# A change to a kernel

A Trainium2 kernel in Tile. Each change is traced through the code before it is run; then its result is given, and at the end why.

## The inputs

From the reference program:

~~~python
D_MODEL = 1024
BATCH = 1
SEQ = 1024
DEPTH = 2
N_MIXERS = 2
N_A_LAYERS = (DEPTH + 1) // 2
N_B_LAYERS = DEPTH // 2
RMS_EPS = 1e-6
LRU_WIDTH = D_MODEL
LRU_HEADS = 4
LRU_BLOCK = LRU_WIDTH // LRU_HEADS
CONV_WIDTH = 4
LRU_C = 8.0
RWKV_HEAD = 64
RWKV_HEADS = D_MODEL // RWKV_HEAD
DECAY_LORA = 64
AAA_LORA = 64
GATE_LORA = 128
RWKV_GN_EPS = 64e-5
MEM_LEN = 256
MEM_HEADS = 4
MEM_HEAD_DIM = D_MODEL // MEM_HEADS
D_FF = 4 * D_MODEL
kernel_name = "hybrid_rglru_rwkv7_memxattn"
~~~

The reference program's inputs, by name, type and shape:

~~~text
x: float32 [1, 1024, 1024]
mem: float32 [1, 256, 1024]
ln_gains: float32 [2, 6, 1024]
mem_norm: float32 [1024]
a_conv_w: float32 [1, 4, 1024]
a_conv_b: float32 [1, 1024]
a_w_in: float32 [1, 1024, 2048]
a_b_in: float32 [1, 2048]
a_gate_w: float32 [1, 2, 4, 256, 256]
a_gate_b: float32 [1, 2, 4, 256]
a_lambda: float32 [1, 1024]
a_w_out: float32 [1, 1024, 1024]
a_b_out: float32 [1, 1024]
b_mu: float32 [1, 6, 1024]
b_w_rkv: float32 [1, 3, 1024, 1024]
b_w0: float32 [1, 1024]
b_w1: float32 [1, 1024, 64]
b_w2: float32 [1, 64, 1024]
b_a0: float32 [1, 1024]
b_a1: float32 [1, 1024, 64]
b_a2: float32 [1, 64, 1024]
b_g1: float32 [1, 1024, 128]
b_g2: float32 [1, 128, 1024]
b_k_k: float32 [1, 1024]
b_k_a: float32 [1, 1024]
b_r_k: float32 [1, 16, 64]
b_gn_g: float32 [1, 1024]
b_gn_b: float32 [1, 1024]
b_w_o: float32 [1, 1024, 1024]
c_w_q: float32 [2, 1024, 1024]
c_w_kv: float32 [2, 1024, 2048]
c_w_o: float32 [2, 1024, 1024]
m_w_up: float32 [2, 1024, 4096]
m_w_down: float32 [2, 4096, 1024]
~~~

## The kernel

This version passes the check below. Parts that the changes do not touch are left out, as marked.

~~~python
from contextlib import ExitStack
import concourse.bass as bass
import concourse.tile as tile
from concourse import mybir
from concourse.masks import make_identity
F32 = mybir.dt.float32
F32R = mybir.dt.float32r
AF = mybir.ActivationFunctionType
ALU = mybir.AluOpType
AX = mybir.AxisListType
# ... lines 11 to 22 stand in the diff
class Nothing:
    def __getattr__(self, name):
        return self
    def __getitem__(self, key):
        return self
    def __call__(self, *a, **k):
        return self
    def __iter__(self):
        return iter([self, self])
class Net:
    def __init__(self, ctx, tc, I, plan=None):
# ... lines 34 to 40 stand in the diff
        self.n = 0
        if self.rec:
            self.tc = self.nc = self.ctx = Nothing()
            ctx = tc = Nothing()
        else:
            self.tc, self.nc, self.ctx = tc, tc.nc, ctx
        self.cpool = ctx.enter_context(tc.tile_pool(name="cp", bufs=1))
        self.up = ctx.enter_context(tc.tile_pool(name="up", bufs=1))
        self.zp = ctx.enter_context(tc.tile_pool(name="zp", bufs=1))
        self.sp = ctx.enter_context(tc.tile_pool(name="sp", bufs=24))
        self.pstack = None
        self.psum_layout(4, 0)
# ... lines 53 to 59 left out
        self.mem = [self.unit() for _ in range(2)]
        for i, t in enumerate(self.mem):
# ... lines 62 to 71 left out
    def unit(self, dt=F32, tag="u"):
        return self.up.tile([128, 1024], dt, name=self.nm(tag), tag=tag, bufs=BUFS[tag])
    def half_big(self, shape, dt=F32):
        return self.zp.tile([128] + shape, dt, name=self.nm("z"), tag="z", bufs=2)
    def big(self, shape=(8, 512)):
        return [self.half_big(list(shape)) for _ in range(2)]
    def small(self, n=4):
        return self.sp.tile([128, 4], F32, name=self.nm("s"), tag="s")[:, :n]
    def psum_layout(self, two, one):
        if self.rec:
            self.pp = self.pq = Nothing()
            return
        if self.pstack is not None:
            self.pstack.close()
        self.pstack = self.ctx.enter_context(ExitStack())
        pool = lambda n, b: self.pstack.enter_context(self.tc.tile_pool(name=self.nm(n), bufs=b, space=PSUM))
        self.pp = pool("pp", two) if two else None
        self.pq = pool("pq", one) if one else None
    def psum(self):
        return self.pp.tile([128, 1024], F32, name=self.nm("p"), tag="p")
    def bank(self):
        return self.pq.tile([128, 512], F32, name=self.nm("q"), tag="q")
    def dram(self, shape, dt=F32):
        n = self.nm("d")
        return self.dp.tile(shape, dt, name=n, tag=n)
    def cols(self):
        nc, I = self.nc, self.I
        self.col_rows = rows = []
# ... lines 100 to 102 left out
        def add(name, ap, n):
            nonlocal pos
            rows.append((ap.rearrange("a (k p) -> (a k) p", p=128), pos, n * 8))
            self.coli[name] = pos
            pos += n * 8
# ... lines 108 to 123 left out
    def cols_fill(self, queue, upto):
# ... lines 125 to 132 left out
        p = self.part()
# ... lines 134 to 144 left out
        return t
    def split(self, src, h=None, l=None, view=None, eng=None):
        h = self.unit(F32R) if h is None else h
        l = self.unit(F32R) if l is None else l
        hv, lv = (h, l) if view is None else (view(h), view(l))
        self.nc.scalar.copy(hv, src)
        (eng or self.nc.vector).tensor_tensor(lv, src, hv, ALU.subtract)
        return h, l
    def load(self, desc):
# ... lines 154 to 168 stand in the diff
                f = (2 * desc[2] + i) * 128
                dma(t.rearrange("p (k f) -> p k f", f=128), w[:, f:f + 128].rearrange("(k p) f -> p k f", p=128))
            return two
        raw = self.unit()
        if kind == "f":
            dma(raw.rearrange("p (k f) -> p k f", f=128), w.rearrange("(k p) f -> p k f", p=128))
        elif kind == "k":
            n = 128 // len(w)
            for i, r in enumerate(w):
                dma(raw[i * n:i * n + n], r)
        elif kind == "g":
            for g in range(2):
                dma(raw[:, g * 512:g * 512 + 512].rearrange("p (k j) -> p k j", k=2),
                    w[g].rearrange("(k p) j -> p k j", p=128))
        elif kind == "v":
            dma(raw.rearrange("p (k f) -> p k f", f=256), w.rearrange("(k p) f -> p k f", p=128))
        return raw
# ... lines 186 to 192 stand in the diff
        while self.within(i, self.loaded, self.depth + self.ahead):
            self.raws[self.loaded] = self.load(self.plan[self.loaded])
            self.loaded += 1
            self.advance(i)
# ... lines 197 to 203 stand in the diff
            raw = self.raws.pop(j)
            kind = self.plan[j][0]
# ... lines 206 to 215 stand in the diff
    def part(self):
        return self.bank() if self.pq is not None else self.psum()[:, 0:512]
    def wf(self, w, f):
        return self.take(("f", w[:, f * 128:f * 128 + 128]))
    def wk(self, rows):
        return self.take(("k", rows if isinstance(rows, list) else [rows]))
    def mm3(self, o, a, b, first, last, **kw):
        ah, al = a
        bh, bl = b
        mm = self.nc.tensor.matmul
        mm(o, ah, bh, start=first, stop=False, **kw)
        mm(o, ah, bl, start=False, stop=False, **kw)
        mm(o, al, bh, start=False, stop=last, **kw)
    def rstd(self, src, junk, n=D, eps=EPS, ss=None):
        nc = self.nc
        if ss is None:
            ss = self.small(1)
            nc.scalar.activation(junk, src, AF.Square, accum_out=ss)
# ... lines 234 to 243 left out
    def half(self, n=512, tiles=None):
        m = 1024 // n
        c = KT // m
        tiles = [self.unit(F32R) for _ in range(2 * c)] if tiles is None else tiles
        h, l = tiles[:c], tiles[c:]
        at = lambda t, k: t[k // m][:, (k % m) * n:(k % m) * n + n]
        return [(at(h, k), at(l, k)) for k in range(KT)]
    def transpose_in(self, xs, g, raw=None, dst=None):
        nc = self.nc
        n = 128 * len(xs)
        dst = self.half(n) if dst is None else dst
        for k in range(KT):
            if k % 2 == 0:
                p = self.psum()
            o = p[:, (k % 2) * 512:(k % 2) * 512 + n]
            for i, x in enumerate(xs):
                nc.tensor.transpose(o[:, i * 128:i * 128 + 128], x[:, k * 128:k * 128 + 128], self.ident)
            gc = self.colt[:, g + k:g + k + 1]
            h, l = dst[k]
            nc.scalar.activation(h, o, AF.Copy, scale=gc)
            if raw is not None:
                nc.scalar.activation(raw(k), o, AF.Copy, scale=gc)
                nc.gpsimd.tensor_tensor(l, raw(k), h, ALU.subtract)
            else:
                nc.vector.scalar_tensor_tensor(l, o, gc, h, ALU.mult, ALU.subtract)
        return dst
    def combine_in(self, xs, hf, g, B):
        nc = self.nc
        raw = B.setdefault("raw", {})
        for k in range(KT):
            if k % 2 == 0:
                t = raw[hf, k // 2] = self.unit()
                pair = self.psum()
            o = slice((k % 2) * 512, (k % 2) * 512 + 512)
            p = pair[:, o]
            for i, x in enumerate(xs):
                nc.tensor.transpose(p[:, i * 128:i * 128 + 128], x[:, k * 128:k * 128 + 128], self.ident)
            nc.scalar.activation(t[:, o], p, AF.Copy, scale=self.colt[:, g + k:g + k + 1])
        def parts(name, ts, big=False):
            if big:
                z = self.half_big([4, 1024], F32R)
                st = [z[:, i, :] for i in range(4)]
            else:
                st = [self.unit(F32R) for _ in range(4)]
            for i, t in enumerate(ts):
                self.split(t, st[i], st[2 + i])
            at = lambda o, k: st[o + k // 2][:, (k % 2) * 512:(k % 2) * 512 + 512]
            B[name] = [(at(0, k), at(2, k)) for k in range(4)]
        r = lambda h, j: [raw[h, 2 * j + i] for i in range(2)]
        if hf == 0:
            parts("b11", r(0, 0), True)
            parts("b21", r(0, 1), True)
            return
        b11, b21, b12, b22 = r(0, 0), r(0, 1), r(1, 0), r(1, 1)
        for i in range(2):
            nc.vector.tensor_sub(b11[i], b12[i], b11[i])
            nc.gpsimd.tensor_tensor(b12[i], b22[i], b12[i], ALU.subtract)
        t1, t3 = b11, b12
        parts("t1", t1)
        t2 = [self.unit() for _ in range(2)]
        for i in range(2):
            nc.vector.tensor_sub(t2[i], b22[i], t1[i])
            nc.gpsimd.tensor_tensor(b21[i], b21[i], t2[i], ALU.subtract)
        parts("t2", t2)
        parts("t3", t3)
        parts("b22", b22)
        parts("t4", b21)
        del B["raw"]
    def combine_w(self, two, first):
        nc = self.nc
        f0, f1 = two
        a, b = slice(0, 512), slice(512, 1024)
        s, t = self.unit(), self.unit()
        sub = lambda o, x, y: nc.gpsimd.tensor_tensor(o, x, y, ALU.subtract)
        nc.gpsimd.tensor_tensor(s[:, a], f1[:, a], f1[:, b], ALU.add)
        sub(s[:, b], s[:, a], f0[:, a])
        sub(t[:, a], f0[:, a], f1[:, a])
        sub(t[:, b], f0[:, b], s[:, b])
        sh, sl = self.split(s)
        th, tl = self.split(t)
        u = self.unit(F32R)
        self.split(f1[:, b], u[:, a], u[:, b])
        h, l = first
# ... lines 327 to 350 stand in the diff
            ks = slice(k * 128, k * 128 + 128)
            self.mm3(o, (h[:, ks], l[:, ks]), b[k], first and k == 0, last and k == 3, skip_group_check=True)
    def cphase(self, w, n, B, func, evac, ahead=2):
        nc = self.nc
        a, b = slice(0, 512), slice(512, 1024)
        st = {}
        def begin(i):
            two, first = self.take(("w", w, i))
            h, l = first
            x, z = [self.psum()[:, a] for _ in range(2)]
            c0, c1 = self.unit(), self.unit()
            self.product(x, (h[:, a], l[:, a]), B["b11"], True, False)
            nc.scalar.copy(c0[:, a], x)
            self.product(z, (h[:, b], l[:, b]), B["b21"], True, True)
            nc.vector.tensor_add(c0[:, a], c0[:, a], z)
            st[i] = x, c0, c1, two, first
        def finish(i):
            x, c0, c1, two, first = st[i]
            st[i] = x, [], c0, c1, self.combine_w(two, first)
        def p6(x, y, c0, c1, A):
            self.product(x, A["s2"], B["t2"], False, False)
            nc.scalar.copy(c0[:, b], x)
        def p5(x, y, c0, c1, A):
            y.append(self.psum()[:, a])
            self.product(y[0], A["s1"], B["t1"], True, False)
            nc.scalar.copy(c1[:, b], y[0])
        def p7(x, y, c0, c1, A):
            self.product(x, A["s3"], B["t3"], False, False)
            nc.vector.tensor_add(c1[:, b], c1[:, b], x)
        def p3(x, y, c0, c1, A):
            self.product(y[0], A["s4"], B["b22"], False, True)
            nc.vector.tensor_add(c0[:, b], c0[:, b], y[0])
        def p4(x, y, c0, c1, A):
            self.product(x, A["a22"], B["t4"], False, True)
            nc.scalar.activation(c1[:, a], x, func)
        def end(i):
            c0, c1 = st.pop(i)[2:4]
            nc.scalar.activation(c0, c0, func)
            nc.scalar.activation(c1[:, b], c1[:, b], func)
            behind.append(evac(i, c0, c1))
        behind = []
# ... lines 392 to 414 stand in the diff
            ws = [self.wf(w, f) for f in pair]
            ps = [self.psum() for _ in pair]
            for hf in range(2):
                for (wh, wl), p in zip(ws, ps):
                    for k in range(KT):
                        ks = slice(k * 128, k * 128 + 128)
                        s = slice(hf * 512, hf * 512 + 512)
                        self.mm3(p[:, s], (wh[:, ks], wl[:, ks]), x[hf][k],
                                 k == 0, k == KT - 1)
                        if hf and self.between:
                            self.between.pop(0)()
                self.catch_up()
            for f, p in zip(pair, ps):
                evac(f, p)
    def tile_of(self, z):
        return lambda tt: z[tt // 4][:, :, (tt % 4) * 128:(tt % 4) * 128 + 128]
    def tphase(self, rows, z, post):
        zs = {}
        def zsplit(tt):
            if tt < 8:
                zs[tt] = self.split(z(tt), view=lambda t: t.rearrange("p (k t) -> p k t", t=128))
        zsplit(0)
        ws = [self.wk(r) for r in rows]
        zsplit(1)
        for tt in range(8):
            zsplit(tt + 2)
            zh, zl = zs.pop(tt)
            p = self.psum()
            for k in range(KT):
                ks = slice(k * 128, k * 128 + 128)
                wh, wl = ws[k]
                for n in range(2):
                    s = slice(n * 512, n * 512 + 512)
                    self.mm3(p[:, s], (zh[:, ks], zl[:, ks]), (wh[:, s], wl[:, s]), k == 0, k == KT - 1)
            post(tt, p)
    def catch_up(self):
        while self.later:
            self.later.pop(0)()
    def tail(self, grow, xsrc, xdst, nextg, raw=None, last=False, combine=False):
        nc = self.nc
# ... lines 455 to 460 stand in the diff
            xt.append(self.transpose_in(xs, nextg, None if raw is None else (lambda k: raw[hf][:, k, :])))
        todo, held = {}, {}
        def fetch(tt):
            if tt < 8 and tt not in held:
                held[tt] = self.unit()
                nc.sync.dma_start(held[tt], xsrc[tt * 128:tt * 128 + 128, :])
        def first(tt, src, ss):
            o = self.unit()
            r = self.rstd(src, o, ss=ss)
            for n in range(1 + FETCH[last]):
                fetch(tt + n)
            x = held[tt]
            def second():
                if last and tt >= HALVES:
                    for n in range(2):
                        s = slice(n * 512, n * 512 + 512)
                        y = self.unit()
                        nc.vector.scalar_tensor_tensor(y[:, s], src[:, s], r, gb[:, s], ALU.mult, ALU.mult)
                        nc.vector.tensor_add(y[:, s], y[:, s], x[:, s])
                        (nc.sync, nc.scalar)[n].dma_start(xdst[tt * 128:tt * 128 + 128, s], y[:, s])
                    return
                nc.vector.scalar_tensor_tensor(o, src, r, gb, ALU.mult, ALU.mult)
                nc.vector.tensor_add(x, o, x)
                nc.sync.dma_start(xdst[tt * 128:tt * 128 + 128, :], x)
                if last:
                    return
                rn = self.rstd(x, o)
                def third():
                    nc.vector.tensor_scalar(o, x, rn, None, ALU.mult)
                    st["xs"].append(o)
                    if tt % 4 == 3:
                        self.later.append(lambda xs=st["xs"]: turn(xs, tt // 4))
                        st["xs"] = []
                todo[tt, 2] = third
            todo[tt, 1] = second
# ... lines 496 to 502 stand in the diff
    def head(self, x, g, raw=None, beside=(0, 0)):
        xt = []
        ts = [self.unit() for _ in range(8)]
        for i, t in enumerate(ts):
            self.nc.sync.dma_start(t, x[i * 128:i * 128 + 128, :])
        for hf in range(2):
            xs = [self.prenorm_tile(t) for t in ts[hf * 4:hf * 4 + 4]]
            self.memkv(0, beside[hf])
            xt.append(self.transpose_in(xs, g, None if raw is None else (lambda k: raw[hf][:, k, :])))
        return xt
    def lncol(self, layer, i):
        return self.coli["ln"] + (layer * 6 + i) * 8
# ... lines 515 to 529 left out
    def rglru(self, xt, post):
        nc, I = self.nc, self.I
# ... lines 532 to 536 left out
        def u_head(hd):
            def evac(f, p):
# ... lines 539 to 546 left out
                conv[k] = (c, *self.split(c))
            self.fphase(w_in, [8 + 2 * hd, 9 + 2 * hd], xt, evac)
        def g_head(hd):
            wh, wl = self.take(("g", I["a_gate_w"][0, :, hd]))
            for j in range(2):
                k = 2 * hd + j
                t = []
                for g in range(2):
                    p = self.psum()
                    for hf in range(2):
                        s = slice(hf * 512, hf * 512 + 512)
                        for i in range(2):
                            o = (g * 2 + i) * 256 + j * 128
                            _, ch, cl = conv[2 * hd + i]
                            self.mm3(p[:, s], (wh[:, o:o + 128], wl[:, o:o + 128]), (ch[:, s], cl[:, s]), i == 0, i == 1)
                    y = self.unit()
                    nc.scalar.activation(y, p, AF.Tanh, bias=self.gbh[:, g * 8 + k:g * 8 + k + 1], scale=0.5)
                    t.append(y)
                t1, t2 = t
# ... lines 566 to 568 left out
                nc.scalar.activation(q, t1, AF.Exp, bias=sn, scale=sn)
                nc.scalar.activation(t1, t1, AF.Tanh, bias=sc, scale=sc)
                a = self.unit()
                nc.vector.scalar_tensor_tensor(a, q, 1.0, t1, ALU.add, ALU.mult)
                nc.vector.tensor_scalar(a, a, -1.0, 1.0, ALU.mult, ALU.add)
                nc.scalar.activation(t1, t1, AF.Sqrt, scale=0.25)
                nc.vector.scalar_tensor_tensor(t1, q, 1.0, t1, ALU.add, ALU.mult)
                nc.vector.scalar_tensor_tensor(t1, t2, 1.0, t1, ALU.add, ALU.mult)
                nc.vector.tensor_mul(t1, t1, conv[k][0])
                h = self.unit()
                nc.vector.tensor_tensor_scan(h, a, t1, 0.0, ALU.mult, ALU.add)
                hs[k] = h
        ys = {}
        def y_tiles(fs):
# ... lines 583 to 586 left out
            self.fphase(w_in, fs, xt, evac)
# ... lines 588 to 601 left out
        def post_b(tt, p):
            t = self.unit()
            nc.vector.tensor_add(t, p, bb)
            post(tt, t)
        w = I["a_w_out"][0]
        self.tphase([w[k * 128:k * 128 + 128, :] for k in range(KT)], self.tile_of(z), post_b)
    def memory(self):
        nc, I = self.nc, self.I
        ts = self.mem
        self.mtd = self.dram([4, 128, 1024])
        self.kvd = [self.dram([8, 128, 512]) for _ in range(2)]
        self.kv_done = [0, 0]
        self.kv_store = None
        tiles = [self.unit(F32R) for _ in range(4)]
        self.mt = self.half(256, tiles)
        self.transpose_in([self.prenorm_tile(t) for t in ts], self.coli["mem_norm"], dst=self.mt)
        self.mt_tiles = tiles
    def memory_out(self):
        for i, t in enumerate(self.mt_tiles):
            self.pin(self.nc.sync.dma_start(self.mtd[i], t.bitcast(F32)))
    def memory_again(self):
        tiles = [self.unit(F32R) for _ in range(4)]
        for i, t in enumerate(tiles):
            self.nc.gpsimd.dma_start(t, self.mtd[i])
        self.mt = self.half(256, tiles)
    def memkv(self, layer, n):
        nc, w = self.nc, self.I["c_w_kv"][layer]
        for i in range(self.kv_done[layer], self.kv_done[layer] + n):
            p = self.part()
            for j in range(2):
                if i < 4:
                    f = 2 * i + j
                    wh, wl = self.wf(w, f)
                    for k in range(KT):
                        ks = slice(k * 128, k * 128 + 128)
                        self.mm3(p[:, j * 256:j * 256 + 256], (wh[:, ks], wl[:, ks]), self.mt[k], k == 0, k == KT - 1)
                else:
                    c = 1024 + (i - 4) * 256
                    wh, wl = self.take(("v", w[j * 512:j * 512 + 512, c:c + 256]))
                    for k in range(4):
                        ks = slice(k * 256, k * 256 + 256)
                        h, l = self.mt[j * 4 + k]
                        for m in range(2):
                            ms = slice(m * 128, m * 128 + 128)
                            self.mm3(p[:, m * 256:m * 256 + 256], (h[:, ms], l[:, ms]), (wh[:, ks], wl[:, ks]),
                                     j + k + m == 0, j == 1 and k == 3 and m == 1)
            t = self.unit()
            nc.scalar.copy(t[:, 0:512], p)
            self.kv_flush()
            self.kv_store = self.kvd[layer][i], t
        self.kv_done[layer] += n
    def kv_flush(self):
        if self.kv_store is not None:
# ... lines 655 to 657 left out
    def kv_load(self, layer):
        nc = self.nc
        kt, vt = [], []
        for q in range(2):
            t = self.unit()
            for e in range(2):
                nc.sync.dma_start(t[:, e * 512:e * 512 + 512], self.kvd[layer][2 * q + e])
            kt.append(t)
        for m in range(2):
            t = self.unit()
            nc.sync.dma_start(t.rearrange("p (b c) -> p b c", c=256),
                              self.kvd[layer][4:8, :, m * 256:m * 256 + 256].rearrange("b p c -> p b c"))
            vt.append(t)
        return kt, vt
    def xattn(self, layer, xt, post):
        nc, I = self.nc, self.I
        q = {}
        def evac(f, p):
            q[f] = self.split(p)
        if layer == 0:
            self.memkv(1, 8)
        self.kv_flush()
        kt, vt = self.kv_load(layer)
        self.fphase(I["c_w_q"][layer], list(range(8)), xt, evac)
        kt, vt = [[self.split(t) for t in x] for x in (kt, vt)]
        z = self.big()
        def scores(hd, hf):
            p = self.psum()
            for i in range(4):
                tt = hf * 4 + i
                ts = slice(tt * 128, tt * 128 + 128)
                for j in range(2):
# ... lines 690 to 693 left out
                    self.mm3(p[:, i * 256:i * 256 + 256], (qh[:, ts], ql[:, ts]), (kh[:, ks], kl[:, ks]), j == 0, j == 1)
# ... lines 695 to 699 left out
            for i in range(4):
                s = slice(i * 256, i * 256 + 256)
                nc.scalar.activation(e[:, s], p[:, s], AF.Exp, bias=mx[:, i:i + 1], scale=1.0 / 16.0, accum_out=sm[:, i:i + 1])
# ... lines 703 to 707 left out
        def flip(e):
            p = self.psum()
# ... lines 710 to 713 left out
            return self.split(p)
        def values(hd, hf, pt):
            ph, pl = pt
            p = self.psum()
            for j in range(2):
                c = slice(hd * 256 + j * 128, hd * 256 + j * 128 + 128)
                for mt in range(2):
                    s = slice(mt * 512, mt * 512 + 512)
                    vh, vl = vt[mt]
                    self.mm3(p[:, j * 512:j * 512 + 512], (vh[:, c], vl[:, c]), (ph[:, s], pl[:, s]), mt == 0, mt == 1)
            nc.scalar.copy(z[hf][:, 2 * hd:2 * hd + 2, :], p.rearrange("p (j t) -> p j t", t=512))
        steps = [(hd, hf) for hd in range(4) for hf in range(2)]
        es, pts = {}, {}
        for i in range(len(steps) + 2):
            if i < len(steps):
                es[i] = scores(*steps[i])
            if 1 <= i <= len(steps):
                pts[i - 1] = flip(es.pop(i - 1))
            if i >= 2:
                values(*steps[i - 2], pts.pop(i - 2))
        w = I["c_w_o"][layer]
        self.tphase([w[k * 128:k * 128 + 128, :] for k in range(KT)], self.tile_of(z), post)
# ... lines 736 to 816 stand in the diff
POST = lambda nc: nc.vector
LC = 0.5 * 0.6065306597126334
def rwkv_consts(self):
    nc = self.nc
    c = self.const
    self.omu = c([128, 48], "omu")
    nc.vector.tensor_scalar(self.omu, self.colv("mu", 48), -1.0, 1.0, ALU.mult, ALU.add)
    self.w0h = c([128, 8], "w0h")
    nc.vector.tensor_scalar(self.w0h, self.colv("w0"), 0.5, None, ALU.mult)
# ... lines 826 to 853 left out
def rwkv_make_mix(self, X, i, hf):
    nc = self.nc
    out = []
    for j in range(KT // 2):
# ... lines 858 to 865 left out
        h, l = self.split(m)
        out += [(h[:, s], l[:, s]) for s in (slice(0, 512), slice(512, 1024))]
    return out
def rwkv_lora_weights(self, parts):
    nc = self.nc
    raw = self.unit()
# ... lines 872 to 874 left out
    for w, mu, n in parts:
# ... lines 876 to 882 left out
    return [self.split(t) for t in (prev, now)]
def rwkv_early(self):
    rwkv_consts(self)
    I = self.I
    return rwkv_lora_weights(self, [(I["b_w1"][0], 1, 64), (I["b_a1"][0], 4, 64)])
def rwkv(self, X, xt, lw_wa, post):
    nc, I = self.nc, self.I
    mm = nc.tensor.matmul
    hgd = self.dram([128, 1024])
    Vd = self.dram([1024, 2, 512])
    XTd = self.dram([128, 8, 1024])
    G1d, G2d = (self.dram([128, 8, 1024]) for _ in range(2))
    Pd = self.dram([1024, 1024])
    MVd, STd = (self.dram([128, 8, 2, 1024]) for _ in range(2))
    Mod = self.dram([8, 2, 32, 16, 32])
    Ld = self.dram([4, 2, 2, 2, 16, 32, 32])
    Xd = self.dram([4, 2, 2, 2, 16, 32, 32])
    Xnd = self.dram([8, 2, 16, 32, 32])
    self.psum_layout(2, 4)
    lw_g = rwkv_lora_weights(self, [(I["b_g1"][0], 5, 128)])
    maps = [(lw_wa, self.unit(), self.unit()), (lw_g, self.unit(), self.unit())]
    raw = self.unit()
    nc.sync.dma_start(raw[0:64, :], I["b_w2"][0])
    nc.sync.dma_start(raw[64:128, :], I["b_a2"][0])
    wa2 = self.split(raw)
    xk = []
    for hf in range(2):
        o = hf * 512
        for lw, sh, hid in maps:
            ps = [self.bank() for _ in range(2)]
            for (wh, wl), p in zip(lw, ps):
                for k in range(KT):
                    ks = slice(k * 128, k * 128 + 128)
                    self.mm3(p, (wh[:, ks], wl[:, ks]), xt[hf][k], k == 0, k == KT - 1)
            nc.scalar.copy(sh[:, o:o + 512], ps[0])
            nc.vector.tensor_add(hid[:, o + 1:o + 512], ps[1][:, 1:], sh[:, o:o + 511])
            if hf:
                nc.vector.tensor_add(hid[:, 512:513], ps[1][:, 0:1], sh[:, 511:512])
            else:
                nc.vector.tensor_copy(hid[:, 0:1], ps[1][:, 0:1])
        if hf:
            h = maps[0][2]
            nc.scalar.activation(h[0:64, :], h[0:64, :], AF.Tanh)
            hwa = self.split(h)
        self.catch_up()
        xk.append(rwkv_make_mix(self, X, 2, hf))
# ... lines 929 to 938 left out
    def decay(f):
        cs = slice(f * 128, f * 128 + 128)
        c1 = lambda t: t[:, f:f + 1]
        lw, a = self.unit(), self.unit()
        for t, r, b in ((lw, slice(0, 64), self.w0h), (a, slice(64, 128), self.a0h)):
            for hf in range(2):
                s = slice(hf * 512, hf * 512 + 512)
                p = self.bank()
                self.mm3(p, (wa2[0][r, cs], wa2[1][r, cs]), (hwa[0][r, s], hwa[1][r, s]), True, True)
                nc.scalar.activation(t[:, s], p, AF.Tanh, bias=c1(b), scale=0.5)
# ... lines 949 to 958 left out
    def prep(f, pk):
        cs = slice(f * 128, f * 128 + 128)
        c1 = lambda t: t[:, f:f + 1]
# ... lines 962 to 965 left out
        nc.vector.tensor_scalar(kp, a, self.col("k_a", f), c1(self.kam), ALU.mult, ALU.add)
        nc.vector.tensor_mul(kp, kp, pk)
        sq = self.unit()
        nc.scalar.activation(sq, kk, AF.Square)
        nc.vector.tensor_mul(a, a, kk)
        at = kk
        nc.vector.scalar_tensor_tensor(ch(at)[:, :, 1:], ch(kk)[:, :, 1:], -1.0, ch(P)[:, :, :63], ALU.mult, ALU.mult)
        nc.vector.tensor_scalar(at[:, ::64], kk[:, ::64], -1.0, None, ALU.mult)
        nc.sync.dma_start(MVd[:, f, 0, :], at)
# ... lines 975 to 979 left out
        st_k[f] = sq, a, at
    def sums(f):
        ps = sm[f] = self.bank()
        for tt in range(8):
            self.between.append(lambda tt=tt: mm(ps[:, tt * 2:tt * 2 + 2], st_k[f][0][:, tt * 128:tt * 128 + 128], self.ind,
                                                 start=True, stop=True))
    def gram(f):
        sq, a, at = st_k.pop(f)
        ps = sm.pop(f)
        d2 = self.sp.tile([128, 16], F32, name=self.nm("d2"), tag="d2", bufs=3)
        nc.vector.tensor_scalar(d2.rearrange("p (h t) -> p h t", h=2), ps[:, 0:16].rearrange("p (t h) -> p h t", h=2), 1e-24, None, ALU.max)
# ... lines 991 to 997 left out
        for e in range(2):
            pg = self.bank()
            for c in range(8):
                s = slice(c * 64, c * 64 + 64)
                sc = slice(e * 512 + c * 64, e * 512 + c * 64 + 64)
                for h in range(2):
                    rs = slice(h * 64, h * 64 + 64)
                    mm(pg[rs, s], a[rs, sc], at[rs, sc], start=True, stop=True)
# ... lines 1006 to 1013 left out
    def solve(q):
        L, xt_, tmp = (self.unit() for _ in range(3))
# ... lines 1016 to 1045 left out
    def merge(q):
        for f in (2 * q, 2 * q + 1):
# ... lines 1048 to 1051 left out
            ps = self.bank()
            for c in range(16):
                s = slice(c * 32, c * 32 + 32)
                for h in range(2):
                    mm(ps[r1[h], s], XN[r0[h], 512 + c * 32:544 + c * 32], XN[r0[h], s], start=True, stop=True, tile_position=(h * 64, h * 64 + 32))
            for h in range(2):
                nc.scalar.copy(XN[r1[h], 512:1024], ps[r1[h], :])
            ps = self.bank()
            for c in range(16):
                s = slice(c * 32, c * 32 + 32)
                for h in range(2):
                    mm(ps[r0[h], s], XN[r1[h], 512 + c * 32:544 + c * 32], xc[r1[h], c, 32:64],
                       start=True, stop=True, tile_position=(h * 64 + 32, h * 64))
            for h in range(2):
                nc.scalar.copy(xc[r0[h], :, 32:64], ps[r0[h], :].rearrange("p (c t) -> p c t", t=32))
            nc.sync.dma_start(XTd[:, f, :], XT)
    def aside(step):
        for fn, steps in ((solve_store, ST), (merge, ME), (merge_load, ML), (solve, SO)):
            if step in steps:
                fn(steps.index(step))
    self.depth, self.ahead = DA
    xr, xv = [], []
    for f in range(8):
        decay(f)
        if f == 7:
            self.later.append(lambda: xr.append(rwkv_make_mix(self, X, 0, 0)))
# ... lines 1078 to 1083 left out
    xr.append(rwkv_make_mix(self, X, 0, 1))
# ... lines 1085 to 1092 left out
    for fs in turns:
        for f in fs:
            early(f)
        if len(fs) > 1:
            self.later.append(lambda: xv.append(rwkv_make_mix(self, X, 3, 0)))
# ... lines 1098 to 1103 left out
    xv.append(rwkv_make_mix(self, X, 3, 1))
    lowr = self.half_big([4, 1024], F32R)
    raw = self.unit()
    nc.sync.dma_start(raw, hgd)
    hg = self.split(raw, lowr[:, 0, :], lowr[:, 1, :])
    raw = self.unit()
    nc.sync.dma_start(raw, I["b_g2"][0])
    g2 = self.split(raw, lowr[:, 2, :], lowr[:, 3, :])
    vk = []
    def evac_v(f, p):
        cs = slice(f * 128, f * 128 + 128)
        vt = self.unit()
        nc.scalar.copy(vt, p)
        pr, kp = ld.pop(f)
        nc.vector.scalar_tensor_tensor(pr, pr, self.col("r_k", f), kp, ALU.mult, ALU.mult)
        if f % 2 == 0:
            vk[:] = [self.unit() for _ in range(2)]
        for e in range(2):
            pt = self.bank()
            for i in range(4):
                tt = e * 4 + i
                nc.tensor.transpose(pt[:, i * 128:i * 128 + 128], vt[:, tt * 128:tt * 128 + 128], self.ident)
            nc.scalar.copy(vk[e].rearrange("p (t h g i) -> p t h g i", h=2, g=2, i=64)[:, :, :, f % 2, :],
# ... lines 1127 to 1141 left out
        for src, dst in ((g1, G1d), (vt, G2d)):
# ... lines 1143 to 1153 left out
    def load(n):
# ... lines 1155 to 1164 left out
        for g in range(2):
            st = self.unit().rearrange("p (e q w t) -> p e q w t", e=2, q=4, w=2)
# ... lines 1167 to 1203 left out
            nc.gpsimd.tensor_tensor(scv[:, qs], s["st"][g], s["pcc"][:, qs].unsqueeze(3).broadcast_to([128, 4, 2, 64]), ALU.mult)
# ... lines 1205 to 1275 left out
    self.depth, self.ahead = 2, 3
# ... lines 1277 to 1279 left out
    for c in range(16):
# ... lines 1281 to 1287 left out
        W, U, S, wsb = [], [], [], []
# ... lines 1289 to 1342 left out
    rows = []
# ... lines 1344 to 1347 left out
def network(net, I, out):
# ... lines 1349 to 1354 left out
    xt = net.head(x[0], net.lncol(0, 0), beside=START[1:])
# ... lines 1356 to 1358 left out
    post, nxt = net.tail(g(0, 1), x[0], x[1], net.lncol(0, 2))
    net.rglru(xt, post)
    for l in range(2):
        if l == 1:
            xt = nxt
            post, nxt = net.tail(g(1, 1), x[3], x[4], net.lncol(1, 2))
            rwkv(net, raw, xt, early[0], post)
        post, xt = net.tail(g(l, 3), x[3 * l + 1], x[3 * l + 2], net.lncol(l, 4), combine=True)
        net.xattn(l, nxt, post)
        raw = []
        if l == 0:
            post, nxt = net.tail(g(0, 5), x[2], x[3], net.lncol(1, 0), raw=raw)
        else:
            post, nxt = net.tail(g(1, 5), x[5], x[6], None, last=True)
        net.mlp(l, xt, raw, post, (lambda: early.append(rwkv_early(net))) if l == 0 else None)
def kernel(**inputs):
# ... lines 1375 to 1378 left out
    arrays, I = {}, {}
    for name in inputs:
        a = np.ascontiguousarray(inputs[name])
        arrays["in_" + name] = a
        I[name] = nc.dram_tensor("in_" + name, a.shape, mybir.dt.from_np(a.dtype), kind="ExternalInput").ap()
# ... lines 1384 to 1391 left out
~~~

## The check

Each version is built for the chip and then run in the instruction-level simulator with its race detector on. The run must end, and the outputs must be finite and agree with the reference within bounds. A version can fail by a data race, a semaphore race, a deadlock, NaN or inf, wrong values, a read of memory that it has not written, or a refusal by the build. The simulator fills memory that was never written with NaN and refuses most reads of bytes that still belong to an earlier tile. Tile gives a tile its slot at its first write; tiles of one tag take their slots in the order in which the code first writes them, while other ready work may be reordered; a deadlock over slots is found when the kernel is built.

## Change 1, to the kernel above

~~~diff
--- before.py
+++ after.py
@@ -11,12 +11,15 @@
 PSUM = bass.MemoryType.PSUM
 DRAM = bass.MemoryType.DRAM
 BUFS = {"u": 45}
-LATE = 4
+LATE = 2
 FETCH = (0, 2)
 HALVES = 6
 START = (1, 2, 2)
 UP = (2, 2)
 DOWN = (2, 2)
+DSUMS = {"t1": ((0, 0), (0, 1), (0, 0)), "t2": ((0, 0), (1, 1), (0, 0)),
+         "t3": ((0, 1), (1, 1), (0, 1)), "t4": ((1, 0), (1, 0), (0, 0))}
+ROOM = {"w": 2, "d": 0}
 D = 1024
 KT = 8
 EPS = 1e-6
@@ -34,7 +37,7 @@
         self.rec = plan is None
         self.plan = [] if self.rec else plan
         self.taken = self.loaded = self.split_done = 0
-        self.raws, self.parts = {}, {}
+        self.raws, self.parts, self.rows = {}, {}, {}
         self.later, self.between = [], []
         self.depth, self.ahead = 2, 3
         self.I = I
@@ -154,15 +157,20 @@
         kind, w = desc[0], desc[1]
         dma = self.nc.sync.dma_start
         if kind == "d":
+            v = w.rearrange("(j e p) (n c) -> e n p j c", e=2, p=128, n=2)
+            raw = {}
+            for e, n in ((0, 0), (1, 0), (0, 1), (1, 1)):
+                raw[e, n] = [self.unit() for _ in range(2)]
+                for i, t in enumerate(raw[e, n]):
+                    dma(t.rearrange("p (j c) -> p j c", j=2), v[e, n, :, 2 * i:2 * i + 2, :])
+            return raw
+        if kind == "a":
             two = [self.unit() for _ in range(2)]
             for i, t in enumerate(two):
-                dma(t, w[i * 128:i * 128 + 128, :])
+                dma(t.rearrange("p (j c) -> p j c", j=2), self.spill[w][:, desc[2], 2 * i:2 * i + 2, :])
             return two
-        if kind == "a":
-            two = [self.unit()[:, 0:896] for _ in range(2)]
-            for j, t in enumerate(two):
-                dma(t.rearrange("p (q t) -> p q t", t=128), self.spill[w][:, j, :, desc[2]])
-            return two
+        if kind == "b":
+            return None
         if kind == "w":
             two = [self.unit() for _ in range(2)]
             for i, t in enumerate(two):
@@ -186,7 +194,7 @@
     def take(self, desc):
         if self.rec:
             self.plan.append(desc)
-            return Nothing() if desc[0] in "da" else (Nothing(), Nothing())
+            return Nothing() if desc[0] in "dab" else (Nothing(), Nothing())
         i = self.taken
         assert self.plan[i][0] == desc[0], (self.plan[i], desc)
         self.taken += 1
@@ -197,7 +205,7 @@
         self.advance(i)
         return self.parts.pop(i)
     def within(self, i, j, room):
-        return j < len(self.plan) and sum(1 + (e[0] in "wd") for e in self.plan[i + 1:j + 1]) <= room
+        return j < len(self.plan) and sum(ROOM.get(e[0], 1) for e in self.plan[i + 1:j + 1]) <= room
     def advance(self, i):
         while self.split_done < self.loaded and self.within(i, self.split_done, self.depth):
             j = self.split_done
@@ -206,10 +214,11 @@
             if kind == "w":
                 self.parts[j] = raw, self.split(raw[0])
             elif kind == "d":
-                self.parts[j] = self.combine_d(raw)
+                self.parts[j] = self.rows[self.plan[j][2]] = raw
             elif kind == "a":
-                hl = [[self.unit(F32R)[:, 0:896] for _ in range(2)] for _ in raw]
-                self.parts[j] = [self.split(t, *x) for t, x in zip(raw, hl)]
+                self.parts[j] = [self.split(t) for t in raw]
+            elif kind == "b":
+                self.parts[j] = self.combine_d(*self.plan[j][1:])
             else:
                 self.parts[j] = self.split(raw)
             self.split_done += 1
@@ -327,24 +336,14 @@
         return {"a11": (h[:, a], l[:, a]), "a12": (h[:, b], l[:, b]), "a22": (u[:, a], u[:, b]),
                 "s1": (sh[:, a], sl[:, a]), "s2": (sh[:, b], sl[:, b]),
                 "s3": (th[:, a], tl[:, a]), "s4": (th[:, b], tl[:, b])}
-    def combine_d(self, two):
-        nc = self.nc
-        f0, f1 = two
-        a, b = slice(0, 512), slice(512, 1024)
-        s, t = self.unit(), self.unit()
-        sub = lambda o, x, y: nc.gpsimd.tensor_tensor(o, x, y, ALU.subtract)
-        sub(s[:, a], f0[:, b], f0[:, a])
-        sub(s[:, b], f1[:, b], s[:, a])
-        sub(t[:, a], f1[:, b], f0[:, b])
-        sub(t[:, b], f1[:, a], s[:, b])
-        u = self.unit(F32R)
-        self.split(f0[:, a], u[:, a], u[:, b])
-        wh, wl = self.split(f1)
-        sh, sl = self.split(s, eng=nc.gpsimd)
-        th, tl = self.split(t, eng=nc.gpsimd)
-        return {"b11": (u[:, a], u[:, b]), "b21": (wh[:, a], wl[:, a]), "b22": (wh[:, b], wl[:, b]),
-                "t1": (sh[:, a], sl[:, a]), "t2": (sh[:, b], sl[:, b]),
-                "t3": (th[:, a], tl[:, a]), "t4": (th[:, b], tl[:, b])}
+    def combine_d(self, name, g):
+        f = self.rows[g]
+        if name in DSUMS:
+            o, x, y = DSUMS[name]
+            for i in range(2):
+                self.nc.gpsimd.tensor_tensor(f[o][i], f[x][i], f[y][i], ALU.subtract)
+            return [self.split(f[o][0]), self.split(f[o][1], eng=self.nc.gpsimd)]
+        return [self.split(t) for t in f[{"b11": (0, 0), "b21": (1, 0), "b22": (1, 1)}[name]]]
     def product(self, o, a, b, first, last):
         h, l = a
         for k in range(4):
@@ -392,23 +391,26 @@
         def rest():
             while behind:
                 behind.pop(0)()
-        for i in range(ahead):
-            begin(i)
-            finish(i)
-        self.catch_up()
-        for step in (p5, p6, p7, p3, p4):
-            for i in range(ahead):
-                step(*st[i])
-        for i in range(ahead):
-            end(i)
-        for i in range(ahead, n):
+        def together(two, mid=lambda: None):
+            for i in two:
+                begin(i)
+                finish(i)
+            mid()
+            for step in (p5, p6, p7, p3, p4):
+                for i in two:
+                    step(*st[i])
+            for i in two:
+                end(i)
+        together(range(ahead), self.catch_up)
+        for i in range(ahead, n - 2):
             begin(i)
             finish(i)
             rest()
             for step in (p6, p5, p7, p3, p4):
                 step(*st[i])
             end(i)
-        rest()
+        together(range(n - 2, n), rest)
+        return rest
     def fphase(self, w, fs, x, evac):
         for i in range(0, len(fs), 2):
             pair = fs[i:i + 2]
@@ -455,6 +457,7 @@
         gb = self.bcast(grow)
         st = {"xs": []}
         xt = {} if combine else []
+        mlp = last or raw is not None
         def turn(xs, hf):
             if combine:
                 return self.combine_in(xs, hf, nextg, xt)
@@ -496,7 +499,7 @@
         def post(tt, src, ss=None):
             self.catch_up()
             first(tt, src, ss)
-            for t, n in ((tt - 1, 1), (tt - 2, 2)) + (((7, 1), (6, 2), (7, 2)) if tt == 7 else ()):
+            for t, n in ((tt - 1, 1), (tt - 2, 2)) + (((tt, 1), (tt - 1, 2), (tt, 2)) if tt == 7 or mlp and tt == 3 else ()):
                 if (t, n) in todo:
                     todo.pop((t, n))()
         return post, xt
@@ -736,81 +739,77 @@
     def mlp(self, layer, xt, raw, post, late=None):
         nc, I = self.nc, self.I
         up, down = I["m_w_up"][layer], I["m_w_down"][layer]
-        self.spill = spill = [self.dram([128, 2, 7, 4, 128]) for _ in range(8)]
+        self.spill = spill = [self.dram([128, 7, 4, 512]) for _ in range(4)]
+        half = lambda t: t.rearrange("p (e c) -> p e c", e=2)
         def out(i, c0, c1):
+            to = spill[i // 4][:, :, i % 4, :]
             for c in (c0, c1):
                 nc.scalar.activation(c, c, AF.Square)
+            nc.sync.dma_start(to[:, 0], c0[:, 0:512])
+            nc.sync.dma_start(to[:, 1:3], half(c1))
             def sums():
-                r11, r21 = [c0.rearrange("p (q e t) -> p e q t", e=2, t=128)[:, e] for e in range(2)]
-                r12, r22 = [c1.rearrange("p (q e t) -> p e q t", e=2, t=128)[:, e] for e in range(2)]
-                st = [self.unit().rearrange("p (e q t) -> p e q t", e=2, t=128) for _ in range(2)]
-                s1, s2, s3, s4 = [t[:, e] for t in st for e in range(2)]
+                r11, r21 = [half(c0)[:, e] for e in range(2)]
+                r12, r22 = [half(c1)[:, e] for e in range(2)]
+                st = [self.unit() for _ in range(2)]
+                s1, s2, s3, s4 = [half(t)[:, e] for t in st for e in range(2)]
                 tt = nc.gpsimd.tensor_tensor
                 tt(s1, r21, r22, ALU.add)
                 tt(s2, s1, r11, ALU.subtract)
+                nc.gpsimd.dma_start(to[:, 3:5], half(st[0]))
                 tt(s3, r11, r21, ALU.subtract)
                 tt(s4, r12, s2, ALU.subtract)
-                g, j = i // 2, i % 2
-                both = lambda c: c.rearrange("p (q e t) -> p e q t", e=2, t=128)
-                put = lambda q, src: nc.sync.dma_start(spill[g][:, j, q], src)
-                put(0, r11)
-                for q, t in ((1, both(c1)), (3, st[0]), (5, st[1])):
-                    for e in range(2):
-                        put(q + e, t[:, e])
+                nc.gpsimd.dma_start(to[:, 5:7], half(st[1]))
             return sums
         self.depth, self.ahead = UP
-        self.cphase(up, 16, xt, AF.Relu, out)
+        rest = self.cphase(up, 16, xt, AF.Relu, out)
         self.depth, self.ahead = DOWN
         acc = self.big((4, 1024))
         raw += [t.rearrange("p t (k c) -> p (t k) c", c=512) for t in acc]
-        A = dict(p1=0, p2=1, p4=2, p5=3, p6=4, p7=5, p3=6)
-        B = dict(p1="b11", p2="b21", p4="t4", p5="t1", p6="t2", p7="t3", p3="b22")
-        W = lambda g, j: self.take(("d", down[(4 * g + 2 * j) * 128:(4 * g + 2 * j + 2) * 128, :]))
         left, right = slice(0, 512), slice(512, 1024)
-        nxt = [W(0, 0), W(0, 1)]
-        for g in range(8):
-            ws, nxt = nxt, []
+        steps = (("p1", 0, "b11", left, True, False, ((0, left, True),)),
+                 ("p2", 1, "b21", right, True, True, ((0, left, False),)),
+                 ("p5", 3, "t1", right, True, False, ((1, right, True),)),
+                 ("p6", 4, "t2", left, False, False, ((0, right, True),)),
+                 ("p3", 6, "b22", right, False, True, ((0, right, False),)),
+                 ("p7", 5, "t3", left, False, False, ((1, right, False),)),
+                 ("p4", 2, "t4", left, False, True, ((1, left, True),)))
+        W = lambda g: self.take(("d", down[g * 1024:g * 1024 + 1024, :], g))
+        W(0)
+        for g in range(4):
             if late is not None and g == LATE:
                 late()
-            for p in range(4):
-                at = [acc[p // 2][:, (2 * p + e) % 4, :] for e in range(2)]
-                r = self.take(("a", g, p))
-                x, y, z = [self.psum()[:, left] for _ in range(3)]
-                def prod(o, n, first, last):
-                    q = slice(A[n] * 128, A[n] * 128 + 128)
-                    for j in range(2):
-                        self.mm3(o, [t[:, q] for t in r[j]], ws[j][B[n]], first and j == 0, last and j == 1, skip_group_check=True)
-                def add(o, src, new=False):
-                    if new and g == 0:
-                        nc.scalar.copy(o, src)
-                    else:
-                        nc.vector.tensor_add(o, o, src)
-                prod(x, "p1", True, False)
-                add(at[0][:, left], x, True)
-                prod(z, "p2", True, True)
-                add(at[0][:, left], z)
-                prod(y, "p5", True, False)
-                add(at[1][:, right], y, True)
-                prod(x, "p6", False, False)
-                add(at[0][:, right], x, True)
-                prod(y, "p3", False, True)
-                add(at[0][:, right], y)
-                prod(x, "p7", False, False)
-                add(at[1][:, right], x)
-                prod(x, "p4", False, True)
-                add(at[1][:, left], x, True)
-                if g < 7 and p in (1, 2):
-                    nxt.append(W(g + 1, p - 1))
-                if g == 7:
-                    post(2 * p, at[0])
-                    if layer == 1 and p == 3:
+            ps = [self.psum() for _ in range(4)]
+            for n, (name, qa, qb, bank, begins, ends, to) in enumerate(steps):
+                if n == 5 and g < 3:
+                    W(g + 1)
+                A = self.take(("a", g, qa))
+                B = self.take(("b", qb, g))
+                for p in range(4):
+                    for j in range(4):
+                        at = slice((j % 2) * 512 + p * 128, (j % 2) * 512 + p * 128 + 128)
+                        bt = slice((j % 2) * 512, (j % 2) * 512 + 512)
+                        self.mm3(ps[p][:, bank], [t[:, at] for t in A[j // 2]], [t[:, bt] for t in B[j // 2]],
+                                 begins and j == 0, ends and j == 3, skip_group_check=True)
+                    for e, s, new in to:
+                        o = acc[e][:, p, s]
+                        if new and g == 0:
+                            nc.scalar.copy(o, ps[p][:, bank])
+                        else:
+                            nc.vector.tensor_add(o, o, ps[p][:, bank])
+                    if g == 3 and name == "p3":
+                        post(p, acc[0][:, p, :])
+                    if g == 3 and name == "p7" and layer == 1 and p == 3:
                         sq = [self.small(1) for _ in range(2)]
-                        for s, o in zip((right, left), sq):
-                            nc.scalar.activation(self.unit()[:, s], at[1][:, s], AF.Square, accum_out=o)
-                        nc.gpsimd.tensor_tensor(sq[0], sq[0], sq[1], ALU.add)
-                        post(7, at[1], sq[0])
-                    else:
-                        post(2 * p + 1, at[1])
+                        nc.scalar.activation(self.unit()[:, right], acc[1][:, 3, right], AF.Square, accum_out=sq[0])
+                    if g == 3 and name == "p4":
+                        if layer == 1 and p == 3:
+                            nc.scalar.activation(self.unit()[:, left], acc[1][:, 3, left], AF.Square, accum_out=sq[1])
+                            nc.gpsimd.tensor_tensor(sq[0], sq[0], sq[1], ALU.add)
+                            post(7, acc[1][:, 3, :], sq[0])
+                        else:
+                            post(4 + p, acc[1][:, p, :])
+                if g == 0 and n == 1:
+                    rest()
 SO, ST, ML, ME = (2, 5, 7, 10), (6, 7, 8, 11), (10, 9, 11, 14), (12, 10, 13, 16)
 DA = (2, 1)
 LD = 6
~~~

### Trace

1. Hunks in diff order.
 - Constants: `LATE` 4 to 2; new `DSUMS` and `ROOM = {"w": 2, "d": 0}`; `BUFS = {"u": 45}` stays.
 - `Net.__init__`: new dict `self.rows`.
 - `load`: "d" now writes eight "u" units; "a" writes two units from `self.spill[w]`; "b" returns None.
 - `take`, `within`: "b" joins the kinds; the cost of a prefetched item comes from `ROOM`, default 1.
 - `advance`: "d" keeps its raw units, "a" splits into four units, "b" calls `combine_d`.
 - `combine_d`: one operand per call, four new units, sums written in place over raw units.
 - `cphase`: trips n-2 and n-1 run in `together`; `rest` is returned.
 - `tail`: the post drains at tile 3 as well when `mlp`.
 - `mlp`: spill is four DRAM tiles `[128, 7, 4, 512]`; the down loop has four groups, four PSUM tiles each, 14 a/b takes per group.

2. Spill shapes. `to = spill[i // 4][:, :, i % 4, :]` is [128, 7, 512]. Slot 0 gets `c0[:, 0:512]` (r11), slots 1:3 get c1 (r12, r22), 3:5 get s1 and s2, 5:7 get s3 and s4. The load reads `[:, desc[2], 2*i:2*i+2, :]`, which is [128, 2, 512] into a [128, 1024] unit. The indices `qa` of 0, 1, 3, 4, 6, 5, 2 match r11, r12, s1, s2, s4, s3, r22. The shapes agree.

3. Is every slot of the spill written before its read? Group 0 reads spill[0], written by trips 0 to 3. Trips 14 and 15 write spill[3] slots 3 to 6 in the returned `rest()`, called at `g == 0 and n == 1`. Group 3 is prefetched only near the end of group 2. This closes on `if g == 0 and n == 1: rest()`.

4. In-place sums. Calling f00, f10, f01, f11 by key (e, n): t1 = f01 - f00 goes into f00 after the b11 split; t2 = f11 - t1 also into f00; t3 = f11 - f01 into f01; t4 = f10 - t2 into f10. The take order is b11, b21, t1, t2, b22, t3, t4. The old t1, t2, t3 and t4 had the same form. f10 is read for b21 first, and f01 is overwritten only at t3, after t1. The values agree.

5. PSUM. `psum_layout(4, 0)` gives four two-bank tiles, and the down loop holds all four. `post(4)` runs `catch_up`, hence `transpose_in`, which wants PSUM while `ps[1]` to `ps[3]` still await p4. `ps[0]` is finished by then, so its slot can be recycled through the four transient tiles, and p4 of p = 1 makes no first write. No cycle is needed here.

6. Prefetch depth at the end of the up phase. The plan runs w14, w15, d0, a(0,0), b(b11), a(0,1), b(b21), a(0,3). `UP = (2, 2)`, so loading uses room 4 and splitting room 2. At the take of w14 the costs are w15 2, d0 2, a(0,0) 3, b 4: d0 and a(0,0) are loaded. At the take of w15 the costs are d0 0, a(0,0) 1, b11 2, a(0,1) 3, b21 4. So a(0,1) is loaded, a(0,0) is split, and `combine_d("b11", 0)` runs, all inside that take and therefore before `combine_w(15)`. Question: do these fit in 45 "u" slots together with the two trips in flight?

7. What the up phase holds in "u". In `combine_in` only b11 and b21 use `half_big`. `parts` for t1, t2, t3, b22 and t4 each takes `[self.unit(F32R) for _ in range(4)]`, so 20 units. Trip 15 uses all five operands, through s1 to s4 and a22 of its own `combine_w`, so none can be freed before that runs.

8. The tightest tile is `s` of `combine_w(15)`, allowing for reordering. Order in `together`: begin(14), finish(14), begin(15), finish(15), `mid()`, then the p steps. Tiles that cannot be released until something first written after `s` exists:
 - the operands B: 20;
 - trip 14: c0, since p3 must still add into it; th and tl, since p3 accumulates into y after `nc.scalar.copy(c1[:, b], y[0])`, the first write of c1(14), which is later than `s`; u, since p4 follows the p7 addition into c1. That is 4. sh and sl are allowed to leave early;
 - trip 15: f0 and f1, which `s` and `t` read, and c0: 3. Its h and l are taken as released after begin(15);
 - d0: 8 units, read by later "b" takes;
 - a(0,0) split: 4 units, read by p1 in the down loop;
 - b11 split: 4 units, read there too;
 - a(0,1) raw: 2 units, split at a later take.
 The sum is 20 + 4 + 3 + 8 + 4 + 4 + 2 = 45, every slot.

9. Step 8 is missing two tiles. `together(range(n - 2, n), rest)` calls `rest` only as `mid()`, after finish(15). The sums of trip 13 read c0(13) and c1(13) and write new `st` units first written after `s`. Both are pinned too, which makes 47 against 45 before `s`, `t`, sh and sl are placed. The lines of `bcast` are left out; a unit there would only add to the total.

10. Can anything give way? First writes of one tag keep code order, so c1(14), the `st` units and the down-phase tiles cannot pass `s`. Freeing an operand such as t1 needs sh(15), computed from `s`. Freeing a(0,0) or b11 needs the down loop's PSUM tiles, first written after y(14) and y(15), and y(15) needs sh(15). No exit remains.

11. Was the old code near this? Its B was the same 20, but trip 15 ran alone after trip 14's `end`. Its "d" cost 2, so at w15 it held the seven units of one `combine_d` and two raw units: nine prefetched, against 18 here. `ROOM` of 0 for an eight-unit load is what hides the growth from `within`. A middle trip, such as 8, prefetches only w9 and w10 and stays well below 45.

12. Other places, briefly. The returned `rest` keeps c0 and c1 of 14 and 15 into the down loop, after B is dead. `late()` at g = 2 and the early drain of `post` allocate within later phases; their left-out parts do not alter the finding.

13. Weighing. Indices, sums and spill order close. The slot shortage at `s` of `combine_w(15)` in layer 0 does not depend on the schedule, because the pinned tiles alone exceed the pool. A deadlock over slots is found when the kernel is built, ahead of any numeric result. The forecast is a deadlock.

Verdict before the run: it deadlocks (chance of passing: 6 in 100).

### Result

The version deadlocked.

~~~text
DeadlockException: Deadlock detected!
Tile u1117_7344 (needed by I-7346, InstTensorCopy from kernel.py::153) is waiting for a slot of tag 'u' of pool 'up' (bufs=45); all of that tag's slots are held by u1068_7122, u1069_7123, u1072_7130, u1073_7131, u1074_7134, u1075_7135, u1076_7138, u1077_7139, u1078_7142, u1079_7143, u1082_7148, u1083_7149, u1100_7283, u1106_7321, u1107_7322, u1108_7325, u1109_7328, u1110_7329, u1111_7332, u1112_7333, u1113_7336, u1114_7337, u1115_7340, u1116_7341, u801_5271, u844_5439, u845_5440, u846_5441, u847_5442, u850_5453, u851_5454, u852_5455, u853_5456, u854_5461, u855_5462, u856_5463, u857_5464, u858_ [cut]
If the tiles on a line above must be live at the same time, raise bufs= for their tag or give some of them another tag.
  line 1386, in kernel: with tile.TileContext(nc, schedule_with_timeline_sim=True) as tc:
~~~

## Trying a fix

Steps 6 to 11 found it, though the wait precedes `s`: `u1117` is b11's second high part. Step 9's c0 and c1 are `u1082`, `u1083`; the cut list likely adds `gb`, `u801`. Trip 15 needs fewer down-phase slots; costing "d" 4 in `ROOM` stops prefetch after `u1072`–`u1079`.

~~~diff
--- before.py
+++ after.py
@@ -20,5 +20,5 @@
 DSUMS = {"t1": ((0, 0), (0, 1), (0, 0)), "t2": ((0, 0), (1, 1), (0, 0)),
          "t3": ((0, 1), (1, 1), (0, 1)), "t4": ((1, 0), (1, 0), (0, 0))}
-ROOM = {"w": 2, "d": 0}
+ROOM = {"w": 2, "d": 4}
 D = 1024
 KT = 8
~~~

At w15 only the eight d0 units are prefetched. With 27 pinned earlier, `combine_w(15)` and its inputs add at most ten: 45 before any release, and f0, `s`, sh and sl can leave. The first operands are then split at `W(0)`. Remaining risk is the down loop: about 43 units around `rest()` and at the d hand-over, both with tiles that release unaided, or a fault the deadlock hid, in left-out lines or in the new post drain. Chance of passing: 77 in 100.

The patched version passed the check.

The pass confirms that a cost of 4 for "d" removes the slot deadlock; no chip ran the patched version. It cures the fault with a shorter prefetch: later loads wait behind "d". The forecast's "add at most ten" omits h and l: twelve, hence 47 before any release, though h and l can leave too. Taking `gb` for `u801` guesses at left-out lines.

## Why change 1 failed

The rule stands under "The check": tiles of one tag are first written in code order, so a later first write cannot free slots that an earlier one waits for. Before the change, "d" cost 2 for two raw units, so `within` kept the prefetch in proportion, and the last up trip began after the previous one's `end`. `ROOM` at 0 removed that bound for eight units, while `together` left tiles of trips 13 and 14 pinned at the take of w15.

On a chip. The build stops while the instructions are being ordered, so no program exists and nothing reaches a chip.

The trace in hindsight. The forecast was right, and steps 6 to 9 reach the cause.

Steps 8 and 13 place the block wrongly: "The tightest tile is `s` of `combine_w(15)`" and "slot shortage at `s`". The wait comes earlier, at the second `b11` split, when trip 15's c0 is not yet written.

Step 6 is false in "At the take of w14 ... d0 and a(0,0) are loaded": with cost 0, d0 is loaded at trip 13's take, as w14 and w15 sum to 4.

The sums 45, 47, nine and 18 recount correctly. The `bcast` doubt is likely settled by `u801`. Steps 5 and 12 could not be tested by the first result; the patched version's pass agrees with both.

To carry over. When a prefetch item changes size or its cost in `within`, recount the tag's slots at the phase boundary, including splits made early inside `take` and pending sums of the trip before, and stop at the first write that finds no slot.
